# A change to a kernel

A Trainium2 kernel in raw Bass. Each change is traced through the code before it is run; then its result is given, and at the end why.

## The inputs

From the reference program:

~~~python
D_MODEL = 1024
BATCH = 1
SEQ = 256
DEPTH = 2
D_FF = 2816
DN_HEADS = 4
DN_HEAD_DIM = 128
DN_KEY_DIM = DN_HEADS * DN_HEAD_DIM
DN_VAL_DIM = DN_HEADS * DN_HEAD_DIM
DN_CONV = 4
DN_CHUNK = 64
CV_CHANNELS = 512
CV_KERNEL = 31
MLA_HEADS = 4
MLA_Q_LORA = 384
MLA_KV_LORA = 256
MLA_NOPE = 128
MLA_ROPE = 64
MLA_V = 128
ATTN_BLOCK = 128
ROPE_THETA = 10000.0
N_BRANCHES = 3
DEEPNORM_ALPHA = (2 * DEPTH) ** 0.25
DEEPNORM_BETA = (8 * DEPTH) ** -0.25
NORM_EPS = 1e-5
IN_SIZES = (DN_KEY_DIM, DN_KEY_DIM, DN_VAL_DIM, DN_VAL_DIM, DN_HEADS, DN_HEADS,
            2 * CV_CHANNELS, MLA_Q_LORA, MLA_KV_LORA, MLA_ROPE, N_BRANCHES * D_MODEL)
D_IN = sum(IN_SIZES)
N_MIXERS = 2
CONV_WIDTH = 3
ATTN_GROUPS = ((128, 1), (512, 4), (2048, 16))
N_GROUPS = len(ATTN_GROUPS)
HEADS_PER_GROUP = 5
HEAD_DIM = 64
ATTN_WIDTH = N_GROUPS * HEADS_PER_GROUP * HEAD_DIM
N_EXPERTS = 8
TOP_K = 2
D_FF_EXPERT = 2816
RMS_EPS = 1e-6
N_EVEN = (DEPTH + 1) // 2
N_ODD = DEPTH // 2
def setup_inputs(seed=0):
    out = dict(first_inputs(seed))
    for name, value in second_inputs(seed + 1).items():
        if name != "x":
            out[name + "_2"] = value
    return out
def setup_inputs(seed=0):
    import zlib
    import numpy as np
    out = dict(_drawn_inputs(seed))
    spreads = {}
    factors = {'b_gate': 8.0,
     'dn_a_log': 2.888,
     'dn_norm_w': 18.223,
     'cv_glu_b': 7.794,
     'cv_dw_b': 6.033,
     'cv_ln_g': 8.0,
     'cv_ln_b': 8.0,
     'cv_b_pw2': 4.579,
     'mla_q_norm_w': 8.0,
     'mla_kv_norm_w': 8.0}
    for name, (base, spread) in spreads.items():
        noise = np.random.default_rng([zlib.crc32(name.encode()), seed]).standard_normal(out[name].shape)
        drawn = base * np.exp(spread * noise) if base else spread * noise
        out[name] = jnp.asarray(drawn.astype(out[name].dtype))
    for name, factor in factors.items():
        out[name] = (out[name] * factor).astype(out[name].dtype)
    return out
~~~

## The kernel

This version passes the check below. Parts that the changes do not touch are left out, as marked.

~~~python
from contextlib import ExitStack
import numpy as np
import concourse.bass as bass
from concourse import mybir
F32 = mybir.dt.float32
F32R = mybir.dt.float32r
I32 = mybir.dt.int32
ALU = mybir.AluOpType
ACT = mybir.ActivationFunctionType
AX = mybir.AxisListType
P = 128
SEQ, D, DEPTH = 256, 1024, 2
TT = SEQ // P
KD = D // P
# ... lines 15 to 29 left out
PANEL = 512
GATE_PANELS = 3 * D // PANEL
AH, AD, AG, AJ = 15, 64, 3, 5
AW = AH * AD
# ... lines 34 to 49 left out
PI_SAFE = 3.1415925
MIXER_PANELS = (
    [("qkv", [("w_in", 0, D, PANEL * i, PANEL)]) for i in range(3)]
    + [("glu", [("w_in", 0, D, C_GLU + PANEL * i, PANEL)]) for i in range(2)]
    + [("z", [("w_in", 0, D, C_Z, 520)]),
       ("lora", [("w_in", 0, D, C_CQ, PANEL)]),
       ("lora", [("w_in", 0, D, C_CQ + PANEL, C_GATE - C_CQ - PANEL)])]
    + [("gate", [("w_in", 0, D, C_GATE + PANEL * i, PANEL)]) for i in range(GATE_PANELS)]
    + [("cv_out", [("cv_w_pw2", 0, CV, 0, D)]),
       ("dn_out", [("dn_w_o", 0, HEADS * HD, 0, D)]),
       ("mla_up", [("mla_w_uq", 0, QL, 0, HEADS * (NOPE + ROPE)), ("mla_w_ukv", 0, KVL, 0, HEADS * (NOPE + VD))]),
       ("mla_out", [("mla_w_o", 0, HEADS * VD, 0, D)]),
       ("out", [("w_out", 0, D // 2, 0, D)]),
       ("out", [("w_out", D // 2, D // 2, 0, D)])])
SECOND_PANELS = (
    [("conv_in", [("conv_w_in_2", 0, D, PANEL * i, PANEL)]) for i in range(6)]
    + [("conv_out", [("conv_w_out_2", 0, D // 2, 0, D)]), ("conv_out", [("conv_w_out_2", D // 2, D // 2, 0, D)])]
    + [("qk", [("attn_w_qkv_2", 0, D, PANEL * i, min(PANEL, 2 * AW - PANEL * i))]) for i in range(4)]
    + [("v", [("attn_w_qkv_2", 0, D, 2 * AW + 480 * i, 480)]) for i in range(2)]
    + [("attn_out", [("attn_w_o_2", 0, PANEL, 0, D)]),
       ("attn_out", [("attn_w_o_2", PANEL, 384, 0, D), ("attn_w_o_2", 896, 64, 0, D)])])
assert len(MIXER_PANELS) == MIX_USES
COLUMN_USES, ROW_USES = (1, 2, 3, 4, 8, 9, 10, 11, 12, 13), (5, 6)
SPLIT_USES = sorted(COLUMN_USES + ROW_USES)
# ... lines 74 to 86 stand in the diff
    return DEPTH * SECOND_LAYER + 16 * sum(u <= use and u % 2 == use % 2 for u in SECOND_SPLIT)
GATHERED, X_READY = second_half_landed(18), second_half_landed(19)
E_WIDTH, E_STEPS = 512, 6
E_LOADS = 3 * E_STEPS
E_START = (512, 0, 1024, 1536, 2048, 2560)
E_WORDS = KD * E_WIDTH
E_AT = (2 * DEPTH + 1) * NS
E_BASE = E_AT + 1
E_TURNED = 4 * (DEPTH * 3 + 4)
E_ORDER = ["g1", "u1", "d0", "g2", "u2", "d1", "g3", "u3", "d2", "g4", "u4", "d3", "g5", "u5", "d4", "g0", "d5", "u0"]
E_SLOT = dict(g1=0, u1=1, d0=2, g2=3, u2=0, d1=1, g3=2, u3=3, d2=0, g4=1, u4=2, d3=3, g5=0, u5=4, d4=1, d5=5, g0=2, u0=3)
E_AFTER = dict(g1="u5", u1="d4", d0="g0", g2="u0", u2="g1", d1="u1", g3="d0", u3="g2", d2="u2", g4="d1", u4="g3", d3="u3",
               g5="d2", u5="d2", d4="g4", d5="d5", g0="u4", u0="d3")
E_NARROW = ("g5", "u5", "d5")
def expert_cols(s):
    return min(E_WIDTH, FF - s * E_WIDTH)
def load_number(name):
    return 3 + E_ORDER.index(name)
def slot_loads(name):
    own = [m for m in E_ORDER if E_SLOT[m] == E_SLOT[name]]
    return len(own), own.index(name)
PANEL_WORDS = max(sum(-(-rows // P) * cols for _, rows, cols in [(m, r, c) for m, _, r, _, c in pieces])
                  for _, pieces in MIXER_PANELS + SECOND_PANELS)
def landed(use):
    return 16 * sum(len(MIXER_PANELS[u][1]) for u in range(use % 2, use + 1, 2))
LANDED_LAYER = [landed(MIX_USES - 2), landed(MIX_USES - 1)]
def landed_second(use):
    return DEPTH * LANDED_LAYER[use % 2] + 16 * sum(len(SECOND_PANELS[u][1]) for u in range(use % 2, use + 1, 2))
E_IN = [16 * E_AT] * 3 + [16 * 2 * DEPTH * MOD_UNITS] + [landed_second(len(SECOND_PANELS) - 2), landed_second(len(SECOND_PANELS) - 1)]
assert len(SECOND_PANELS) % 2 == 0
def build(nc, a, out):
    with ExitStack() as ctx:
# ... lines 119 to 122 left out
        def v3(tile, at, *dims):
            n = int(np.prod(dims))
            piece = tile[:, at:at + n]
            if len(dims) == 1:
                return piece
            names = "abcd"[:len(dims)]
            return piece.rearrange(f"p ({' '.join(names)}) -> p {' '.join(names)}", **dict(zip(names, dims)))
# ... lines 130 to 141 left out
        HT = sb("HT", [P, KD, SEQ])
# ... lines 143 to 177 left out
        banks = ctx.enter_context(nc.psum_tensor("banks", [P, 8, 512], F32))
# ... lines 179 to 187 left out
        def expert_shape(name):
            cols = expert_cols(int(name[1]))
            return (cols // P, D) if name[0] == "d" else (KD, cols)
# ... lines 191 to 255 left out
        conv_x, attn_x = parts(12288, 2048, KD, SEQ), parts(13824, 2048, KD, SEQ)
        a_v = v3(arena, 0, TT, AW)
        a_qk = v3(arena, 2048, TT, 2 * AW)
        a_rot = v3(arena, 5888, TT, 2 * AW)
# ... lines 260 to 263 left out
        a_o = v3(arena, 19584, TT, AW)
        a_oT = v3(arena, 9728, KD, SEQ)
        a_t = v3(mod_sum, 0, 2, AW)
        a_t2 = v3(mod_unit, 0, 2, AW)
# ... lines 268 to 314 left out
        panel_used = sem("panel_used")
# ... lines 316 to 319 left out
        pair_done, pair_taken = sem("pair_done"), sem("pair_taken")
# ... lines 321 to 354 left out
        slots_taken, scattered, sum_done = sem("slots_taken"), sem("scattered"), sem("sum_done")
        half_high, half_low, half_used, mix_low = weigh_turned, weigh_taken, slots_taken, weigh_ready
# ... lines 357 to 361 left out
        def expert_done(i, name, before=False):
            return i * E_LOADS + load_number(name) + 1 - (E_LOADS if before else 0)
        def expert_half(i, name, h, before=False):
            return E_BASE + expert_done(i, name, before) * 2 - 1 + h
        def mix_half(q):
            use, h = SPLIT_USES[q // 2], q % 2
            if use in ROW_USES:
                cols = 520 if use == 5 else PANEL
                return [v3(t[use % 2], 0, KD, cols)[:, 4 * h:4 * h + 4, 0:512] for t in (panel, panel_rest)] + [v3(mix_high, q % 3 * 2048, 4, 512)]
            return [v3(t[use % 2], 0, KD, PANEL)[:, :, h * SEQ:(h + 1) * SEQ] for t in (panel, panel_rest)] + [v3(mix_high, q % 3 * 2048, KD, SEQ)]
        def second_part(use, h):
            name, (piece,) = SECOND_PANELS[use]
            cols = piece[4]
            q = 2 * SECOND_SPLIT.index(use) + h
            if name == "conv_in":
                return [v3(t[use % 2], 0, KD, cols)[:, :, h * SEQ:(h + 1) * SEQ] for t in (panel, panel_rest)] + [v3(mix_high, q % 3 * 2048, KD, SEQ)]
            return [v3(t[use % 2], 0, KD, cols)[:, 4 * h:4 * h + 4, :] for t in (panel, panel_rest)] + [v3(mix_high, q % 3 * 2048, 4, cols)]
        def second_high_count(use, h):
            return HIGHS + stage_of(use) + 2 * SECOND_SPLIT.index(use) + h + 1
        def second_low_count(use, h):
            return LOWS + 2 * SECOND_SPLIT.index(use) + h + 1
# ... lines 383 to 387 left out
        def _(sp):
# ... lines 389 to 429 left out
            def panel_load(pieces, use, parity, l=None):
                sp.wait_ge(panel_used, use + 1)
                at = 0
                for name, r0, nr, c0, cols in pieces:
                    k = -(-nr // P)
                    src = a[name][bass.ds(l, 1), r0:r0 + nr, c0:c0 + cols] if l is not None else a[name][0:1, r0:r0 + nr, c0:c0 + cols]
                    if nr % P:
                        dst = panel[parity][0:nr, at:at + cols]
                        src = src.rearrange("o p n -> p (o n)")
                    else:
                        dst = v3(panel[parity], at, k, cols)
                        src = src.rearrange("o (k p) n -> p (o k) n", p=P)
                    sp.dma_start(dst, src).then_inc(panel_in[parity], 16)
                    at += k * cols
            def split_load(pieces, use, l):
                name, r0, nr, c0, cols = pieces[0]
                src = a[name][bass.ds(l, 1), r0:r0 + nr, c0:c0 + cols].rearrange("o (k p) n -> p (o k) n", p=P)
                dst = v3(panel[use % 2], 0, KD, cols)
                for h, landed_half in enumerate((panel_in, panel_in_second)):
                    if use in COLUMN_USES and use - 2 in COLUMN_USES:
                        sp.wait_ge(pair_done, l * 22 + (2 * (use - 2) + h + 1 if use < 8 else 2 * (use - 2) + h - 5))
                    else:
                        sp.wait_ge(panel_used, l * MIX_USES + use + 1)
                    part_of = (lambda t: t[:, 4 * h:4 * h + 4, :]) if use in ROW_USES else (lambda t: t[:, :, h * SEQ:(h + 1) * SEQ])
                    sp.dma_start(part_of(dst), part_of(src)).then_inc(landed_half[use % 2], 16)
            def second_split_load(piece, use):
                name, r0, nr, c0, cols = piece
                src = a[name][0:1, r0:r0 + nr, c0:c0 + cols].rearrange("o (k p) n -> p (o k) n", p=P)
                dst = second_part(use, 0)[0], second_part(use, 1)[0]
                for h, landed_half in enumerate((panel_in, panel_in_second)):
                    if use - 2 not in SECOND_SPLIT:
                        sp.wait_ge(panel_used, DEPTH * MIX_USES + use + 1)
# ... lines 462 to 468 stand in the diff
                sp.dma_start(row_g[:], row(a[which + "_g"][bass.ds(l, 1), :])).then_inc(norm_in, 16)
                sp.dma_start(row_b[:], row(a[which + "_b"][bass.ds(l, 1), :])).then_inc(norm_in, 16)
            def param_loads(l):
                def to(at, n, name, pat, **kw):
                    sp.dma_start(rows[at:at + n, 0, :], a[name][bass.ds(l, 1)].rearrange(pat, **kw)).then_inc(param_in, 16)
                to(ROW_GATE, 24, "b_gate", "o (b p) -> (o b) p", p=P)
                to(ROW_CONV, 48, "dn_conv_w", "o j (b p) -> (o j b) p", p=P)
                to(ROW_GLU, 8, "cv_glu_b", "o (b p) -> (o b) p", p=P)
                to(ROW_DWB, 4, "cv_dw_b", "o (b p) -> (o b) p", p=P)
                to(ROW_LNG, 4, "cv_ln_g", "o (b p) -> (o b) p", p=P)
                to(ROW_LNB, 4, "cv_ln_b", "o (b p) -> (o b) p", p=P)
                to(ROW_PW, 8, "cv_b_pw2", "o (b p) -> (o b) p", p=P)
                to(ROW_QN, QB, "mla_q_norm_w", "o (b p) -> (o b) p", p=P)
                to(ROW_KVN, KVB, "mla_kv_norm_w", "o (b p) -> (o b) p", p=P)
                sp.dma_start(rows[0:TAPS * CB, 1, :],
                             a["cv_dw_w"][bass.ds(l, 1)].rearrange("o j (b p) -> (o j b) p", p=P)).then_inc(param_in, 16)
                sp.dma_start(norm_row[:], row(a["dn_norm_w"][bass.ds(l, 1), :])).then_inc(param_in, 16)
                sp.dma_start(head_rows[:, 0:HEADS], row(a["dn_a_log"][bass.ds(l, 1), :])).then_inc(param_in, 16)
                sp.dma_start(head_rows[:, HEADS:], row(a["dn_dt_bias"][bass.ds(l, 1), :])).then_inc(param_in, 16)
            sp.dma_start(H[:], a["x"][0].rearrange("(t p) d -> p t d", p=P)).then_inc(setup_in, 16)
            sp.dma_start(rows[0:96, 0, :], a["mod_b_2"].rearrange("i j (b p) -> (i j b) p", p=P)).then_inc(setup_row, 16)
            sp.dma_start(rows[96:128, 0, :], a["norm_g_2"].rearrange("i j (b p) -> (i j b) p", p=P)).then_inc(setup_row, 16)
            sp.dma_start(rows[0:8, 1, :], a["c_2"].rearrange("o (b p) -> (o b) p", p=P)).then_inc(setup_row, 16)
            sp.dma_start(rows[8:32, 1, :], a["conv_w_2"][0].rearrange("j (b p) -> (j b) p", p=P)).then_inc(setup_row, 16)
# ... lines 493 to 496 left out
            with sp.Fori(0, DEPTH) as l:
# ... lines 498 to 511 left out
                sp.wait_ge(pair_done, l * 22 + 22)
                ffn_loads(of_layer("ffn2_w_gate", l), of_layer("ffn2_w_up", l), of_layer("ffn2_w_down", l), n + NS,
                          (mod[:, 1].rearrange("o (k p) n -> p (o k) n", p=P), l * 2 + 1), lambda: norm_loads("ln3", l))
            for use, (name, pieces) in enumerate(SECOND_PANELS):
                if use in SECOND_SPLIT:
# ... lines 517 to 521 left out
            first = [a[name][0, 0:1].rearrange("o (k p) n -> p (o k) n", p=P) for name in ("moe_w_gate_2", "moe_w_up_2")]
            c = slice(E_START[0], E_START[0] + E_WIDTH)
            sp.wait_ge(panel_used, 2 + DEPTH * MIX_USES + len(SECOND_PANELS))
            for h, landed_half in enumerate((expert_in, expert_in_second)):
                sp.dma_start(half_of(expert_tile("g0"), h), half_of(first[0], h)[:, :, c]).then_inc(landed_half[E_SLOT["g0"]], 16)
            sp.wait_ge(grow_done, 4)
            for h, landed_half in enumerate((expert_in, expert_in_second)):
                sp.dma_start(half_of(expert_tile("u0"), h), half_of(first[1], h)[:, :, c]).then_inc(landed_half[E_SLOT["u0"]], 16)
# ... lines 530 to 618 left out
        mm = nc.tensor.matmul
# ... lines 620 to 622 left out
        def split_mm(out, w, x, start, stop):
            mm(out, w[0], x[0], start=start, stop=False)
            mm(out, w[0], x[1], start=False, stop=False)
            return mm(out, w[1], x[0], start=False, stop=stop)
        def ffn_in(bank, weights):
            for f in range(FB):
                for k in range(KD):
                    last = split_mm(banks[:, bank, f * SEQ:(f + 1) * SEQ], [w[:, k, f * P:(f + 1) * P] for w in weights],
# ... lines 631 to 640 left out
        def down_block(units, weights, f, t, start, stop):
            for c in range(2):
                last = split_mm(banks[:, 2 * t + c, :], [u[:, f, t * P:(t + 1) * P] for u in units],
                                [w[:, f, c * 512:(c + 1) * 512] for w in weights], start, stop)
            return last
        def ffn_down_last(pe, n):
            for t in range(TT):
                for s, units, weights in ((NS - 2, unit_parts, down_parts), (NS - 1, last_unit_parts, last_down_parts)):
# ... lines 649 to 651 left out
                    for f in range(FB):
                        last = down_block(units, weights, f, t, False, s == NS - 1 and f == FB - 1)
                    if t == TT - 1:
                        last.then_inc(down_done, 1)
                    elif s == NS - 1:
                        last.then_inc(tile_done, 1)
        def ffn_down(pe, n, s, first=False, final=False, units=unit_parts, weights=down_parts, width=SEQ):
            pe.wait_ge(down_low, n + s + 2)
            pe.wait_ge(act_ready, n + s + 1)
            for f in range(FB):
                for t in range(width // P):
                    last = down_block(units, weights, f, t, first and f == 0, final and f == FB - 1)
            last.then_inc(down_done, 1)
        def ffn_pe(pe, n, f):
# ... lines 666 to 670 left out
            ffn_down(pe, n, 0, first=True)
# ... lines 672 to 685 left out
        def expert_in_pe(pe, i, name, bank, skipped=0):
            w = expert_parts(name)
            cols = expert_cols(int(name[1]))
            for h in range(2):
                pe.wait_ge(expert_lo, expert_half(i, name, h))
                for k in range(KD // 2 * h, KD // 2 * (h + 1)):
                    last = split_mm(banks[:, bank, 0:cols], [v[:, k, :] for v in slot_x_parts], [v[:, k, :] for v in w], k == 0, k == KD - 1)
# ... lines 693 to 704 left out
        def expert_down_pe(pe, i, s, step, skipped=0):
# ... lines 706 to 708 left out
            def block(f, c):
                return split_mm(banks[:, c, :], [u[:, f, :] for u in slot_unit_parts], [v[:, f, c * 512:(c + 1) * 512] for v in w],
# ... lines 711 to 726 left out
        def expert_pe(pe, i, final=False):
# ... lines 728 to 751 left out
            pe.wait_ge(slots_taken, SLOTS_TAKEN + i + 1)
# ... lines 753 to 778 left out
        def panel_high(act, n, s, landed_, done, tile, weights, high):
            act.wait_ge(landed_, (n + s) * 16 + 16)
            act.wait_ge(done, n + s + 1)
            for half in halves(tile):
                act_fn(weights[0][:, half, :], tile[:, half, :], ACT.Copy).then_inc(high, 1)
# ... lines 784 to 799 left out
        def x_high_act(act, x=x_parts, width=SEQ):
            for half in halves(HT):
                act_fn(x[0][:, half, :], HT[:, half, 0:width], ACT.Copy).then_inc(x_high, 1)
# ... lines 803 to 841 left out
        def expert_act(act, i, weigh_act, gathered_act, slots_act, last=False):
# ... lines 843 to 876 left out
        def ht_act(act, before, t):
            for half in range(2):
                act.wait_ge(turned, before + 2 * t + half + 1)
                act_fn(HT[:, 4 * half:4 * half + 4, t * P:(t + 1) * P],
# ... lines 881 to 886 left out
        def mod_vec(dve, m, j, cols):
            dve.wait_ge(mod_in, (m * MOD_UNITS + j) * 16 + 16)
            ts(mod_sum[:, cols], mod_w[:, 0, :], misc_col[:, 0:1], None, ALU.mult)
            for k in range(1, KD):
                dve.drain()
                stt(mod_sum[:, cols], mod_w[:, k, :], misc_col[:, k:k + 1], mod_sum[:, cols], ALU.mult, ALU.add)
            dve.drain().then_inc(mod_used, 1)
        def panel_low(dve, n, s, high, tile, weights, low):
            for i, half in enumerate(halves(tile)):
                dve.wait_ge(high, (n + s) * 2 + i + 1)
                last = tt(weights[1][:, half, :], tile[:, half, :], weights[0][:, half, :].bitcast(F32), ALU.subtract)
# ... lines 898 to 904 left out
        def x_low_vec(dve, f, x=x_parts, width=SEQ):
            for i, half in enumerate(halves(HT)):
                dve.wait_ge(x_high, f * 2 + i + 1)
                tt(x[1][:, half, :], HT[:, half, 0:width], x[0][:, half, :].bitcast(F32), ALU.subtract).then_inc(x_low, 1)
# ... lines 909 to 917 left out
        def ffn_vec(dve, n, m=None):
            def step(s, final=False):
# ... lines 920 to 923 left out
                elif m is not None:
# ... lines 925 to 956 left out
        def expert_vec(dve, i, last=False):
# ... lines 958 to 998 left out
        def mixer_pe(pe, l):
            def panel_ready(use):
                pe.wait_ge(panel_in[use % 2], l * LANDED_LAYER[use % 2] + landed(use))
                return panel[use % 2]
            def pair_bank(i):
                if i >= 4:
                    pe.wait_ge(pair_taken, l * 23 + i - 3)
                return banks[:, 4 + i % 4, :]
            def half_ready(q):
                pe.wait_ge(half_low, l * MIX_HALVES + q + 1)
                return mix_half(q)[:0:-1]
            def projection(use, first_pair):
                for j in range(2):
                    weights = half_ready(2 * SPLIT_USES.index(use) + j)
                    bank = pair_bank(first_pair + j)
                    for half in range(2):
                        for k in range(KD):
                            last = split_mm(bank[:, half * SEQ:(half + 1) * SEQ], [w[:, k, half * P:(half + 1) * P] for w in weights],
                                            [v[:, k, :] for v in x_parts], k == 0, k == KD - 1)
                    last.then_inc(pair_done, 1)
                    if j == 1:
                        pe.drain().then_inc(panel_used, 1)
# ... lines 1021 to 1027 left out
            def project_tile(tile, j, t):
                for half in range(2):
                    c = (2 * j + half) * P
                    for k in range(KD):
                        last = mm(banks[:, 4 + j, half * SEQ + t * P:half * SEQ + (t + 1) * P], tile[:, k, c:c + P],
                                  HT[:, k, t * P:(t + 1) * P], start=k == 0, stop=k == KD - 1)
# ... lines 1034 to 1039 left out
            first_panel = v3(panel_ready(0), 0, KD, PANEL)
# ... lines 1041 to 1046 left out
            project_tile(first_panel, 0, 1).then_inc(pair_done, 1)
            project_tile(first_panel, 1, 1).then_inc(pair_done, 1)
            pe.drain().then_inc(panel_used, 1)
            pe.wait_ge(mix_low, l + 1)
# ... lines 1051 to 1054 left out
            def row_halves(use, bank):
                for h in range(2):
                    weights = half_ready(2 * SPLIT_USES.index(use) + h)
                    for t in range(TT):
                        for j in range(4):
                            k = 4 * h + j
                            last = split_mm(banks[:, bank + t, :], [v[:, k, t * P:(t + 1) * P] for v in x_parts],
                                            [w[:, j, :] for w in weights], k == 0, k == KD - 1)
                    last.then_inc(half_used, 1)
# ... lines 1064 to 1066 left out
            tile = v3(panel_ready(5), 0, KD, 520)
            for t in range(TT):
                for k in range(KD):
                    mm(small_bank[:, 8 * t:8 * t + 8], HT[:, k, t * P:(t + 1) * P], tile[:, k, 512:520],
                       start=k == 0, stop=k == KD - 1)
            pe.drain().then_inc(panel_used, 1)
            row_halves(6, 2)
            pe.drain().then_inc(panel_used, 1)
            tile = v3(panel_ready(7), 0, KD, 192)
            for t in range(TT):
                for k in range(KD):
                    last = mm(small_bank[:, 16 + 192 * t:208 + 192 * t], HT[:, k, t * P:(t + 1) * P], tile[:, k, :],
                              start=k == 0, stop=k == KD - 1)
            last.then_inc(lora_done, 1)
            pe.drain().then_inc(panel_used, 1)
            pe.wait_ge(pair_taken, l * 23 + 10)
# ... lines 1083 to 1159 left out
            pe.wait_ge(pair_taken, l * 23 + 23)
# ... lines 1161 to 1186 left out
            cv_tile = v3(panel_ready(14), 0, CB, D)
# ... lines 1188 to 1213 left out
            pe.drain().then_inc(panel_used, 1)
# ... lines 1215 to 1220 left out
            tile = v3(panel_ready(15), 0, HEADS, D)
# ... lines 1222 to 1224 left out
            pe.drain().then_inc(panel_used, 1)
# ... lines 1226 to 1232 left out
            tile = panel_ready(16)
# ... lines 1234 to 1256 left out
            pe.drain().then_inc(panel_used, 1)
# ... lines 1258 to 1290 left out
            tile = v3(panel_ready(17), 0, HEADS, D)
# ... lines 1292 to 1294 left out
            pe.drain().then_inc(panel_used, 1)
            for i in range(2):
                tile = v3(panel_ready(18 + i), 0, 4, D)
# ... lines 1298 to 1307 left out
            pe.drain().then_inc(panel_used, 2)
# ... lines 1309 to 1313 left out
        def mixer_act(act, l):
# ... lines 1315 to 1318 left out
            def high(q):
# ... lines 1320 to 1324 left out
                if 11 <= q < 15:
                    act.wait_ge(half_used, l * 4 + q - 10)
                elif q > 2:
                    act.wait_ge(pair_done, l * 22 + (q if q < 11 else q - 4))
                raw_, _, dst = mix_half(q)
                copy(dst, raw_).then_inc(half_high, 1)
            def gate_pair(i):
                act.wait_ge(pair_done, l * 22 + (i if i < 19 else 22))
                for half in range(2):
                    b = 2 * (i - 11) + half
                    dst = HT[:, b - KD, :] if KD <= b < 2 * KD else gates[:, b, :]
                    last = act_fn(dst, banks[:, 4 + i % 4, half * SEQ:(half + 1) * SEQ], ACT.Sigmoid,
                                  bias=pcol[:, ROW_GATE + b:ROW_GATE + b + 1])
                last.then_inc(pair_taken, 1)
            act.drain()
            copy(x_parts[0], HT[:]).then_inc(half_high, 1)
# ... lines 1341 to 1345 left out
            for i in range(6):
                act.wait_ge(pair_done, l * 22 + i + 1)
                copy(raw[:, 2 * i:2 * i + 2, 4:260], banks[:, 4 + i % 4, :].rearrange("p (a b) -> p a b", a=2)).then_inc(pair_taken, 1)
# ... lines 1349 to 1351 left out
            for i in range(6, 10):
                act.wait_ge(pair_done, l * 22 + i + 1)
# ... lines 1354 to 1358 left out
                last.then_inc(pair_taken, 1)
# ... lines 1360 to 1371 left out
            copy(lora[:, :, 512:704], banks[:, 6, 16:400].rearrange("p (t c) -> p t c", t=TT)).then_inc(pair_taken, 1)
# ... lines 1373 to 1495 left out
        def mixer_vec(dve, l):
# ... lines 1497 to 1500 left out
            def low(first, last):
                for q in range(first, last):
                    raw_, rest, high = mix_half(q)
                    dve.wait_ge(half_high, l * MIX_SPLITS + q + 2)
                    tt(rest, raw_, high.bitcast(F32), ALU.subtract).then_inc(half_low, 1)
            dve.wait_ge(half_high, l * MIX_SPLITS + 1)
            tt(x_parts[1], HT[:], x_parts[0].bitcast(F32), ALU.subtract).then_inc(mix_low, 1)
# ... lines 1508 to 1534 left out
            dve.wait_ge(pair_taken, l * 23 + 6)
# ... lines 1536 to 1547 left out
            dve.wait_ge(pair_taken, l * 23 + 10)
            tt(glu_pad[:, :, 32:32 + SEQ], glu_a, glu_s, ALU.mult)
            def taps(first, last):
                for j in range(first, last):
# ... lines 1552 to 1656 left out
            for i in range(5):
# ... lines 1658 to 1667 left out
                elif i < 4:
# ... lines 1669 to 1688 left out
            for c in range(4):
# ... lines 1690 to 1705 left out
                for half in range(2):
                    b = 2 * c + half
                    last = stt(merged[:, b, :], banks[:, 4 + c, half * SEQ:(half + 1) * SEQ], pcol[:, ROW_PW + b:ROW_PW + b + 1],
                               HT[:, b, :], ALU.add, ALU.mult)
# ... lines 1710 to 1774 left out
        PAIRS, TAKEN = DEPTH * 22, DEPTH * 23
        @block.tensor
        def _(pe):
            for s in (gate_done, up_done, down_done):
                pe.drain().then_inc(s, 1)
            pe.drain().then_inc(panel_used, 2)
# ... lines 1781 to 1791 left out
                mixer_pe(pe, l)
                turn_h(pe, l * 6 + 4, fill=4)
                spin(0, 2)
                ffn_pe(pe, n + NS, l * 2 + 1)
                pe.wait_ge(norm_done, l * 6 + 7)
                mod_pe(pe, l * 2 + 1, banks[:, 0, 0:24]).then_inc(mod_col_done, 1)
            def norm_pe(j):
                spin(5, (4, 4, 4, 4)[j])
                for t in range(TT):
                    pe.wait_ge(norm_done, 2 * (NORMS + 1 + j) + t + 1)
                    for q in range(4):
                        for half in range(2):
                            b = 2 * q + half
                            last = turn(banks[:, 4 + q, half * SEQ + t * P:half * SEQ + (t + 1) * P], x_norm[:, t, b * P:(b + 1) * P])
                        if t == TT - 1:
                            last.then_inc(turned, 1)
                pe.wait_ge(diag_ready, j + 1)
                for i in range(2):
                    last = mm(banks[:, i, :], ones[:], diag[:, 4 * i:4 * i + 4, :].rearrange("p b c -> p (b c)"), start=True, stop=True)
                last.then_inc(grow_done, 1)
                pe.wait_ge(ht_ready, 4 * (DEPTH + 1 + j))
                pe.wait_ge(grow_ready, j + 1)
            def panel_ready(use):
                pe.wait_ge(panel_in[use % 2], landed_second(use))
# ... lines 1816 to 1840 stand in the diff
            pe.wait_ge(conv_ready, 1)
            for i in range(2):
                tile = v3(panel_ready(6 + i), 0, 4, D)
                for t in range(TT):
                    for k in range(4):
                        for c in range(2):
                            last = mm(banks[:, 2 * t + c, :], conv_o[:, 4 * i + k, t * P:(t + 1) * P], tile[:, k, c * 512:(c + 1) * 512],
                                      start=i == 0 and k == 0, stop=i == 1 and k == 3)
                    if i == 1 and t == 0:
                        last.then_inc(tile_done, 1)
            pe.drain().then_inc(mix_done, 1)
            pe.drain().then_inc(panel_used, 2)
            norm_pe(1)
# ... lines 1854 to 1870 stand in the diff
                for half in range(2):
                    b = 2 * (q % 4) + half
                    n = min(P, AW - b * P)
                    c = (q // 4) * AW + b * P
                    for t in range(TT):
                        last = turn(banks[0:n, q, half * SEQ + t * P:half * SEQ + (t + 1) * P], a_rot[:, t, c:c + n])
                last.then_inc(a_turned, 1)
            pe.wait_ge(a_qk_ready, 8)
            for h in range(AH):
                if h >= 8:
                    pe.wait_ge(a_masked, h - 7)
                r, b = slice((h % 2) * AD, (h % 2 + 1) * AD), h // 2
                mm(banks[:, h % 8, 0:P], a_qT[r, b, 0:P], a_kT[r, b, 0:P], start=True, stop=True)
                mm(banks[:, h % 8, P:3 * P], a_qT[r, b, P:], a_kT[r, b, :], start=True, stop=True).then_inc(a_scored, 1)
            pe.wait_ge(a_masked, AH)
            spin(0, 8)
            for h in range(AH + 1):
                if h < AH:
                    pe.wait_ge(a_exp, h + 1)
                    if h >= 4:
                        pe.wait_ge(a_pT_ready, h - 3)
                    for i in range(3):
                        last = turn(banks[:, 4 + h % 4, i * P:(i + 1) * P], a_s[:, h, i * P:(i + 1) * P])
                    last.then_inc(a_pT_done, 1)
# ... lines 1895 to 1904 left out
            for q in range(4):
                for half in range(2):
                    b = 2 * q + half
                    n = min(P, AW - b * P)
# ... lines 1909 to 1912 left out
            tiles = [v3(panel_ready(14 + i), 0, 4, D) for i in range(2)]
            for t in range(TT):
                for k in range(KD):
                    n = min(P, AW - k * P)
# ... lines 1917 to 1922 left out
            pe.drain().then_inc(panel_used, 2)
            norm_pe(3)
            for t in range(TT):
                for k in range(KD):
                    last = mm(banks[:, 6, t * NE:(t + 1) * NE], HT[:, k, t * P:(t + 1) * P], router[:, k, :], start=k == 0, stop=k == KD - 1)
# ... lines 1928 to 1948 left out
        def _(act):
# ... lines 1950 to 1978 left out
            def norm_act(j, high=False):
                rms_act(j)
                for q in range(4):
                    act.wait_ge(turned, 4 * (NORMS + j) + q + 1)
                    for half in range(2):
                        b = 2 * q + half
                        last = act_fn(HT[:, b, :], banks[:, 4 + q, half * SEQ:(half + 1) * SEQ], ACT.Identity,
                                      scale=mod_scale[:, b:b + 1], bias=mod_col[:, 24 * j + b:24 * j + b + 1])
                    last.then_inc(ht_ready, 1)
                    if high and q % 2:
                        half = halves(HT)[q // 2]
                        act.drain()
                        act_fn(x_parts[0][:, half, :], HT[:, half, :], ACT.Copy).then_inc(x_high, 1)
                act.wait_ge(grow_done, j + 1)
                for i in range(2):
                    last = act_fn(gate_row[:, i * 512:(i + 1) * 512], banks[:, i, :], ACT.Copy)
                last.then_inc(grow_ready, 1)
            def second_x(stage, x):
                act.drain()
                act_fn(x[0], HT[:], ACT.Copy).then_inc(half_high, 1)
            def second_high(use, h):
                q = 2 * (use - 1 if use < 8 else use - 9) + h
                if h == 0:
                    act.wait_ge(panel_in[use % 2], landed_second(use))
                else:
                    act.wait_ge(panel_in_second[use % 2], second_half_landed(use))
                if q > 2 and use < 8:
                    act.wait_ge(pair_done, PAIRS + q)
                elif q > 2:
                    act.wait_ge(half_used, HALVES_USED + q - 2)
# ... lines 2009 to 2035 stand in the diff
                act_fn(dst[:, 6, :], banks[:, bank, 0:SEQ], ACT.Copy)
                return act_fn(dst[0:AW % P, 7, :], banks[0:AW % P, bank, SEQ:], ACT.Copy)
            for q in range(8):
                act.wait_ge(a_turned, q + 1)
                blocks_act(a_qT if q < 4 else a_kT, q, q % 4).then_inc(a_qk_ready, 1)
            act.wait_ge(a_max, 1)
            act_fn(a_up, a_up, ACT.Exp)
            for h in range(AH):
                for t in range(TT):
                    i = t * AH + h
                    s = a_s[:, h, 0:P] if t == 0 else a_s[:, h, P:]
                    act_fn(s, s, ACT.Exp, scale=A_SCALE, bias=a_neg[:, i:i + 1], accum_out=a_sum[:, i:i + 1])
                act.drain().then_inc(a_exp, 1)
            for q in range(4):
                act.wait_ge(a_oT_done, q + 1)
                blocks_act(a_oT, 4 + q, q).then_inc(a_oT_ready, 1)
            norm_act(3)
            act.wait_ge(route_exp, 1)
            act_fn(r_exp, r_exp, ACT.Exp).then_inc(route_exp, 1)
            def gathered_act(i):
                act.wait_ge(gathered, GATHERED + i + 1)
                for b in range(KD):
                    last = act_fn(HT[:, b, 0:P], banks[:, 6 + b // 4, (b % 4) * P:(b % 4 + 1) * P], ACT.Identity,
# ... lines 2059 to 2082 left out
        def _(dve):
# ... lines 2084 to 2112 left out
                    dve.wait_ge(std_ready, (NORMS + j) * TT + t + 1)
                    nc.vector.reciprocal(spread[:, t, 1:2], spread[:, t, 0:1])
                    dve.drain()
                    ts(x_norm[:, t, :], H[:, t, :], spread[:, t, 1:2], None, ALU.mult).then_inc(norm_done, 1)
            def residual(j, src, tile=None, whole=None):
                dve.wait_ge(grow_ready, j + 1)
                if j + 1 < 4:
                    norm_start(j + 1)
                for t in range(TT):
                    if t == 0 and tile is not None:
                        dve.wait_ge(tile_done, tile)
                    if t == 1 and whole is not None:
                        dve.wait_ge(*whole)
                    tt(ffn_tmp[:], src[:, t, :], gate_row[:], ALU.mult)
                    dve.drain()
                    tt(H[:, t, :], H[:, t, :], ffn_tmp[:], ALU.add)
                    dve.drain().then_inc(var_ready, 1)
            def second_x_low(stage, x):
                dve.wait_ge(half_high, HIGHS + 2 * SECOND_SPLIT.index(STAGE_FIRST[stage]) + stage + 1)
                tt(x[1], HT[:], x[0].bitcast(F32), ALU.subtract).then_inc(mix_low, 1)
            def second_low(use, h):
                raw_, rest, high = second_part(use, h)
                dve.wait_ge(half_high, second_high_count(use, h))
                tt(rest, raw_, high.bitcast(F32), ALU.subtract).then_inc(half_low, 1)
# ... lines 2137 to 2144 stand in the diff
                nc.vector.tensor_reduce(hot, ident[:].rearrange("p (m r) -> p r m", r=r), AX.X, ALU.add)
                dve.drain()
                ts(hot, hot, 1.0, -MASKED, ALU.subtract, ALU.mult)
                dve.drain()
                nc.vector.tensor_copy(band[:, g, :, :].rearrange("p i (m r) -> p (i m) r", r=r),
# ... lines 2150 to 2158 stand in the diff
                dve.wait_ge(pair_done, PAIRS + 8 + i + 1)
                tt(v_pad[:, two, 4:260], banks[:, 4 + i, :].rearrange("p (a b) -> p a b", a=2), c_conv[:, two, :], ALU.mult)
                for j in range(3):
                    dve.drain()
                    for b in (2 * i, 2 * i + 1):
                        w = misc_col[:, 8 + 8 * j + b:9 + 8 * j + b]
                        if j == 0:
                            ts(conv_o[:, b, :], v_pad[:, b, 2:2 + SEQ], w, None, ALU.mult)
                        else:
# ... lines 2168 to 2175 stand in the diff
            gate_vec(dve, FFN2, 0)
            x_low_vec(dve, FFNS - 1)
# ... lines 2178 to 2185 stand in the diff
                sin = sine[:, 1, t:t + 1, :].to_broadcast([P, 2 * AH, HALF])
                p0, p1, p2, p3 = [x.rearrange("p (h c) -> p h c", c=HALF) for x in (a_t[:, 0, :], a_t[:, 1, :], a_t2[:, 0, :], a_t2[:, 1, :])]
                x1, x2 = src[:, :, 0:HALF], src[:, :, HALF:]
                dve.drain()
                tt(p0, x1, cos, ALU.mult)
                tt(p1, x2, sin, ALU.mult)
                tt(p2, x2, cos, ALU.mult)
                tt(p3, x1, sin, ALU.mult)
                dve.drain()
                tt(dst[:, :, 0:HALF], p0, p1, ALU.subtract)
                tt(dst[:, :, HALF:], p2, p3, ALU.add).then_inc(a_rotated, 1)
            dve.wait_ge(setup_done, 1)
            for h in range(AH):
                dve.wait_ge(a_scored, h + 1)
                tt(a_s[:, h, :], banks[:, h % 8, 0:3 * P], band[:, h // AJ, :, :].rearrange("p i c -> p (i c)"), ALU.add).then_inc(a_masked, 1)
            dve.drain()
            nc.vector.tensor_reduce(a_neg[:, 0:AH], a_s[:, :, 0:P], AX.X, ALU.max)
            nc.vector.tensor_reduce(a_neg[:, AH:], a_s[:, :, P:], AX.X, ALU.max)
            dve.drain()
            ts(a_neg, a_neg, -A_SCALE, None, ALU.mult)
            dve.drain()
            for t in range(TT):
                own = a_neg[:, t * AH:(t + 1) * AH]
                low = a_low[:, t * AJ:(t + 1) * AJ]
# ... lines 2210 to 2384 left out
~~~

## The check

Each version is built for the chip and then run in the instruction-level simulator with its race detector on. The run must end, and the outputs must be finite and agree with the reference within bounds. A version can fail by a data race, a semaphore race, a deadlock, NaN or inf, wrong values, a read of memory that it has not written, or a refusal by the build. The simulator fills memory that was never written with NaN and refuses most reads of bytes that still belong to an earlier tile.

## Change 1, to the kernel above

~~~diff
--- before.py
+++ after.py
@@ -74,13 +74,13 @@
 MIX_HALVES = 2 * len(SPLIT_USES)
 MIX_SPLITS = MIX_HALVES + 1
 SECOND_LAYER = 16 * len(SPLIT_USES) // 2
-SECOND_SPLIT = (1, 2, 3, 4, 5)
-STAGE_FIRST = (1,)
+SECOND_SPLIT = (9, 10, 11, 12, 13)
+STAGE_FIRST = (9,)
 SECOND_HALVES = 2 * len(SECOND_SPLIT)
 HIGHS, LOWS, X_LOWS = DEPTH * MIX_SPLITS, DEPTH * MIX_HALVES, DEPTH
 WEIGH_TURNED, WEIGH_TAKEN, WEIGH_READY = HIGHS + SECOND_HALVES + len(STAGE_FIRST), LOWS + SECOND_HALVES, X_LOWS + len(STAGE_FIRST)
 HALVES_USED = DEPTH * 4
-SLOTS_TAKEN = HALVES_USED + 0
+SLOTS_TAKEN = HALVES_USED + 10
 def stage_of(use):
     return sum(first <= use for first in STAGE_FIRST)
 def second_half_landed(use):
@@ -462,7 +462,7 @@
                     elif use < 8:
                         sp.wait_ge(pair_done, DEPTH * 22 + 2 * (use - 2) + h + 1)
                     else:
-                        sp.wait_ge(half_used, HALVES_USED + 2 * (use - 11) + h + 1)
+                        sp.wait_ge(half_used, HALVES_USED + 2 * (use - 11) + (2 if use == 13 else h + 1))
                     part_of = src[:, :, h * SEQ:(h + 1) * SEQ] if use < 8 else src[:, 4 * h:4 * h + 4, :]
                     sp.dma_start(dst[h], part_of).then_inc(landed_half[use % 2], 16)
             def norm_loads(which, l):
@@ -1816,25 +1816,16 @@
                 return panel[use % 2]
             norm_pe(0)
             for use in range(6):
-                if use == 0:
-                    tile = v3(panel_ready(use), 0, KD, PANEL)
-                if use == 1:
-                    pe.wait_ge(mix_low, X_LOWS + stage_of(use))
+                tile = v3(panel_ready(use), 0, KD, PANEL)
                 for j in range(2):
                     i = 2 * use + j
-                    if use:
-                        pe.wait_ge(half_low, second_low_count(use, j))
-                        weights = second_part(use, j)[:0:-1]
                     if i >= 4:
                         pe.wait_ge(pair_taken, TAKEN + i - 3)
                     for half in range(2):
                         c = (2 * j + half) * P
                         for k in range(KD):
-                            dst = banks[:, 4 + i % 4, half * SEQ:(half + 1) * SEQ]
-                            if use:
-                                last = split_mm(dst, [w[:, k, half * P:(half + 1) * P] for w in weights], [v[:, k, :] for v in conv_x], k == 0, k == KD - 1)
-                            else:
-                                last = mm(dst, tile[:, k, c:c + P], HT[:, k, :], start=k == 0, stop=k == KD - 1)
+                            last = mm(banks[:, 4 + i % 4, half * SEQ:(half + 1) * SEQ], tile[:, k, c:c + P], HT[:, k, :],
+                                      start=k == 0, stop=k == KD - 1)
                     last.then_inc(pair_done, 1)
                 pe.drain().then_inc(panel_used, 1)
             spin(0, 4)
@@ -1854,17 +1845,31 @@
             spin(2, 1)
             ffn_pe(pe, FFN2, FFNS - 1)
             norm_pe(2)
-            for i in range(12):
-                use, t = 8 + i // 2, i % 2
-                cols = min(PANEL, 2 * AW - PANEL * (i // 2)) if i < 8 else AW // 2
-                tile = v3(panel_ready(use), 0, KD, cols)
-                if i >= 4:
-                    pe.wait_ge(pair_taken, TAKEN + 8 + i - 3)
+            tile = v3(panel_ready(8), 0, KD, PANEL)
+            for t in range(TT):
                 for k in range(KD):
-                    last = mm(banks[:, 4 + i % 4, 0:cols], HT[:, k, t * P:(t + 1) * P], tile[:, k, :], start=k == 0, stop=k == KD - 1)
+                    last = mm(banks[:, 4 + t, :], HT[:, k, t * P:(t + 1) * P], tile[:, k, :], start=k == 0, stop=k == KD - 1)
                 last.then_inc(pair_done, 1)
-                if t == 1:
-                    pe.drain().then_inc(panel_used, 1)
+            pe.drain().then_inc(panel_used, 1)
+            pe.wait_ge(mix_low, X_LOWS + stage_of(9))
+            for use in range(9, 14):
+                first = 2 * (use - 8)
+                cols = SECOND_PANELS[use][1][0][4]
+                if first >= 4:
+                    pe.wait_ge(pair_taken, TAKEN + 8 + first - 2)
+                for h in range(2):
+                    pe.wait_ge(half_low, second_low_count(use, h))
+                    weights = second_part(use, h)[:0:-1]
+                    for t in range(TT):
+                        for j in range(4):
+                            k = 4 * h + j
+                            last = split_mm(banks[:, 4 + (first + t) % 4, 0:cols], [v[:, k, t * P:(t + 1) * P] for v in attn_x],
+                                            [w[:, j, :] for w in weights], k == 0, k == KD - 1)
+                        if h == 1 and t == 0:
+                            last.then_inc(pair_done, 1)
+                    last.then_inc(half_used, 1)
+                pe.drain().then_inc(pair_done, 1)
+                pe.drain().then_inc(panel_used, 1)
             pe.wait_ge(a_rotated, TT)
             pe.wait_ge(pair_taken, TAKEN + 8 + 12)
             for q in range(8):
@@ -2009,27 +2014,29 @@
                 raw_, _, high = second_part(use, h)
                 act_fn(high, raw_, ACT.Copy).then_inc(half_high, 1)
             norm_act(0)
-            second_x(0, conv_x)
-            second_high(1, 0)
-            second_high(1, 1)
             for i in range(8):
                 act.wait_ge(pair_done, PAIRS + i + 1)
                 dst = b_conv if i < 4 else c_conv
                 act_fn(dst[:, 2 * (i % 4):2 * (i % 4) + 2, :], banks[:, 4 + i % 4, :].rearrange("p (a b) -> p a b", a=2), ACT.Copy).then_inc(pair_taken, 1)
-                if i:
-                    second_high(1 + (i + 1) // 2, (i + 1) % 2)
-            second_high(5, 1)
             act.wait_ge(mix_done, DEPTH + 1)
             gate_act(act, FFN2, 0)
             norm_act(1, True)
             ffn_act(act, FFN2)
             norm_act(2)
+            second_x(1, attn_x)
+            for q in range(3):
+                second_high(9 + q // 2, q % 2)
             for i in range(12):
                 act.wait_ge(pair_done, PAIRS + 12 + i + 1)
                 use, t = i // 2, i % 2
                 cols = min(PANEL, 2 * AW - PANEL * use) if i < 8 else AW // 2
                 dst = a_qk[:, t, use * PANEL:use * PANEL + cols] if i < 8 else a_v[:, t, (use - 4) * cols:(use - 3) * cols]
                 act_fn(dst, banks[:, 4 + i % 4, 0:cols], ACT.Copy).then_inc(pair_taken, 1)
+                if i == 1:
+                    second_high(10, 1)
+                elif t == 1 and use < 4:
+                    second_high(use + 10, 0)
+                    second_high(use + 10, 1)
             def blocks_act(dst, bank, q):
                 if q < 3:
                     return act_fn(dst[:, 2 * q:2 * q + 2, :], banks[:, bank, :].rearrange("p (a b) -> p a b", a=2), ACT.Copy)
@@ -2137,8 +2144,6 @@
             dve.drain().then_inc(var_ready, TT)
             norm_start(0)
             norm_vec(0)
-            second_x_low(0, conv_x)
-            second_low(1, 0)
             for g in (1, 2):
                 r = DILATIONS[g]
                 hot = mod_unit[:, KD * P + 16 * g:KD * P + 16 * g + r]
@@ -2150,9 +2155,6 @@
                                       hot.rearrange("p (o r) -> p o r", o=1).to_broadcast([P, 3 * P // r, r]))
             dve.drain().then_inc(angle_ready, 1)
             nc.vector.memset(v_pad[:, :, 0:4], 0.0)
-            for q in range(1, 9):
-                second_low(1 + q // 2, q % 2)
-            dve.drain()
             dve.wait_ge(pair_taken, TAKEN + 8)
             for i in range(4):
                 two = slice(2 * i, 2 * i + 2)
@@ -2168,8 +2170,6 @@
                             stt(conv_o[:, b, :], v_pad[:, b, 2 + j:2 + j + SEQ], w, conv_o[:, b, :], ALU.mult, ALU.add)
                 dve.drain()
                 last = tt(conv_o[:, two, :], conv_o[:, two, :], b_conv[:, two, :], ALU.mult)
-                if i == 0:
-                    second_low(5, 1)
             last.then_inc(conv_ready, 1)
             residual(0, acc, NORMS + 1, (mix_done, DEPTH + 1))
             norm_vec(1)
@@ -2178,8 +2178,13 @@
             ffn_vec(dve, FFN2)
             residual(1, acc, NORMS + 2, (down_done, FFN2 + NS + 1))
             norm_vec(2)
+            second_x_low(0, attn_x)
+            for q in range(9):
+                second_low(9 + q // 2, q % 2)
             dve.wait_ge(pair_taken, TAKEN + 8 + 8)
             for t in range(TT):
+                if t:
+                    second_low(13, 1)
                 src = a_qk[:, t, :].rearrange("p (h c) -> p h c", c=AD)
                 dst = a_rot[:, t, :].rearrange("p (h c) -> p h c", c=AD)
                 cos = cosine[:, 1, t:t + 1, :].to_broadcast([P, 2 * AH, HALF])
~~~

### Trace

1. The hunks, in order.
 - Constants: `SECOND_SPLIT` becomes (9..13), `STAGE_FIRST` (9,), `SLOTS_TAKEN` HALVES_USED+10.
 - SP: the `half_used` wait in `second_split_load` takes +2 for both halves of use 13.
 - PE conv: all six uses go back to plain matmuls on `HT` and `panel`, banks 4-7.
 - PE attention: use 8 plain in banks 4, 5; uses 9-13 split, with `half_low`, `half_used`, `pair_done`, `pair_taken`, `attn_x`.
 - ACT: conv highs removed; `second_x(1, attn_x)` and ten highs added around the copies.
 - DVE: conv lows and one drain removed; `second_x_low(0, attn_x)` and ten lows added, (13,1) inside the rotary loop.

2. Do the constants still agree? `SECOND_HALVES` stays 10 and `STAGE_FIRST` keeps length 1, so the WEIGH bases are unchanged. PE now adds 2 x 5 = 10 to `half_used`, which is the same semaphore as `slots_taken`; +10 matches. `second_half_landed(18)` counts 10 and 12 (formerly 2, 4), `(19)` counts 9, 11, 13 (formerly 1, 3, 5): 32 and 48, unchanged. The per-layer 16*12/2 = 96 also fits six odd and six even split uses.

3. The two halves of a panel with different widths: can a load overwrite live data? Widths are 512 for uses 9 and 10, 384 for use 11 (1920-1536), 480 for 12 and 13.
 - Use 11: h0 is words 0-1536, inside use 9's h0 (0-2048), and waits +1. h1 is 1536-3072, touching both halves of use 9, and waits +2.
 - Use 12: h0 is 0-1920, inside use 10's h0, and waits +3. h1 is 1920-3840, touching both, and waits +4.
 - Use 13: h0 is 0-1920, reaching into use 11's h1 (1536-3072); the new expression gives 2*2+2 = 6 for both halves, which is use 11's second `half_used`.
 PE increments `half_used` on the last matmul of a half, and the Trainium skill's TensorE page states that matmuls complete in program order. Each such matmul follows `half_low`, hence the ACT and DVE reads of the raw words. `panel_rest` has the same geometry and is written only after the high that waited for the load, so it inherits the order.

4. `mix_high` slots q%3, 2048 words each: 4*512 = 2048 fits. High q>2 waits `HALVES_USED + q - 2`; q=3 waits +1, the use of q=0 in the same slot; q=5 waits +3; q=9 waits +7, the use of q=6. DVE's read of the old high precedes that PE use through `half_low`.

5. Landing waits. `landed_second(9)` counts one 16 per odd use, and a split use puts h0 on `panel_in`, h1 on `panel_in_second`, so h0 and `second_half_landed` for h1 match. Could a later load meet an earlier wait? Load 11 follows `half_used` +1, which follows ACT's wait for use 9, h0. Closed; load 15 waits for `panel_used` through use 13. The dispatch lines 517 to 521 are left out.

6. Deadlock, by running the queues. ACT: `second_x` (HIGHS+1), (9,0), (9,1), (10,0). Use 10's load needs use 8 finished on PE. Use 8 needs only `norm_pe(2)`, satisfied by `norm_act(2)`, and its panel, so it proceeds.
 - DVE lows follow in the same order; `second_high_count(9,0)` = HIGHS+2, and `second_x_low` waits HIGHS+1. PE waits `mix_low` X_LOWS+1.
 - ACT i=0, 1 take `pair_done` 13, 14. Then (10,1), q=3, needs +1: PE use 9 h0 (first=2, banks 6, 7, no `pair_taken` wait) supplies it.
 - After i=3: (11,0) needs +2, (11,1) needs +3. PE use 10 waits TAKEN+8+2, met by i=0, 1, and its h0 needs only (10,0). Available.
 - After i=5: (12,0) needs +4, (12,1) needs +5. PE use 11 waits TAKEN+8+4, met by i=2, 3.
 - After i=7: (13,0) needs +6, (13,1) needs +7. PE use 12 waits TAKEN+8+6, met by i=4, 5.
 - i=8..11 need uses 12 and 13. PE use 13 waits TAKEN+8+8, met by i=7.
 DVE's nine lows end with (13,0), issued after i=7; then the `pair_taken` +8+8 wait is already met, tile 0 is rotated, and (13,1) follows. PE needs (13,1) only for use 13 h1. No cycle.

7. PSUM. Uses 9-13 keep two groups open across h, in banks 4+(first+t)%4, which are different banks. `start` is k==0 only on the first of the three products, `stop` at k==7, so no `first_mm` clears another group. `pair_done` for t=0 fires with that bank's last matmul, and PE then writes only the other bank while ACT copies. The drain supplies t=1. Reuse of a bank waits for both copies. Widths 384, 480 and 512 fit one bank.

8. Operand order in `split_mm`: stationary `attn_x` (high, low), moving `[:0:-1]` = (high, rest). The sum is xh*wh + xh*wl + xl*wh, the intended split. `[w[:, j, :]]` has four blocks per half and k = 4h+j. Output copies use the same cols, with 384 at i=6, 7.

9. What does `attn_x` overlap? It starts at word 13824 of `parts`, whose definition is left out. If both parts lie consecutively they end at 17920. `a_qk` ends at 5888, `a_rot` at 9728, `a_o` starts at 19584; the printed views written during the projections are disjoint. `a_s` needs 15*384 = 5760 words and may share these words, but it is written after `a_scored`, and those matmuls follow the last `attn_x` reader on PE. The places of `mix_high`, `panel_rest` and the sine tables are left out; `band` is written in the old code while `mix_high` and `panel_rest` are live, so those are distinct.

10. Removed waits. The conv PE reads `HT` after `norm_pe(0)` has waited for `ht_ready`, and `panel_ready(use)` covers uses 1 to 5; these uses now take the unsplit load if the left-out branch does what its condition says. The removed DVE drain stood after the `v_pad` memset; the first read of columns 2-3 still follows `dve.drain()` at j=0. `conv_ready` still hangs on the last `tt`, with drains between earlier ones.

11. `HT` feeds ACT's `second_x` after `act.drain()` and DVE after `half_high`; the next `HT` write by `norm_act(3)` comes after the whole attention. `half_used` is later raised as `slots_taken`, but only after attention, which follows PE's `pair_done` drains and so its +10.

12. Weighing. No fault was met in counts, halves, banks or queue order. The riskiest access is use 13's first-half load over use 11's second half, closed by `(2 if use == 13 else h + 1)`. What remains is aliasing of `attn_x` in lines not printed. The forecast is a pass.

Verdict before the run: it passes the check (chance of passing: 84 in 100).

### Result

The version passed the check. It also gave the right result on a Trainium2 chip.

## Why change 1 passed

A near version failed with a data race:

~~~text
RaceCondition: Single-core race (core 0)
WRITE(panel1) without proper synchronization with prior op READ(panel_rest1_51) which is PE instruction #10588, but this WRITE is only synchronized with PE instructions through #10574. The current op is SDMA packets on HWDGE queue of SP (qSPDynamicHW) engines 0,1,2,3,4,5,6,7,8,9,10,11,12,13,14,15 (#342 on engine 0).
Prior Instruction I-5732 :  PE Matmult out=[dt.float32@banks_set+3584:[[4096, 128], [1, 384]]] in=[dt.float32r@panel_rest1_51_set+1536:[[4352, 128], [1, 384]], dt.float32r@ffn_arena_49_set+14976:[[21552, 128], [1, 128]]] start_tensor_calc=False stop_tensor_calc=False tile_size=(128, 128) tile_position=(0, 0) 
[cut]
~~~

From that version to this one:

~~~diff
--- before.py
+++ after.py
@@ -463,5 +463,5 @@
                         sp.wait_ge(pair_done, DEPTH * 22 + 2 * (use - 2) + h + 1)
                     else:
-                        sp.wait_ge(half_used, HALVES_USED + 2 * (use - 11) + h + 1)
+                        sp.wait_ge(half_used, HALVES_USED + 2 * (use - 11) + (2 if use == 13 else h + 1))
                     part_of = src[:, :, h * SEQ:(h + 1) * SEQ] if use < 8 else src[:, 4 * h:4 * h + 4, :]
                     sp.dma_start(dst[h], part_of).then_inc(landed_half[use % 2], 16)
~~~

The easiest place to break is the load of use 13 over use 11 in the odd panel. Use 11 is 384 columns wide, so its second half holds words 1536 to 3072. Use 13 is 480 wide, so its first half is words 0 to 1920. They overlap in words 1536 to 1920.

The near version waited `2 * (use - 11) + h + 1`, which is 5 for that half: only use 11's first half. The message fits. The read at `panel_rest1_51_set+1536`, 384 wide into bank 7 (3584/512), is the second product of use 11's second half, t=1, j=0. It is the 14th matmul after the first half's last (12 for t=0, then 2), and 10588 − 10574 = 14. The write is named `panel1` and the read `panel_rest1_51`, so the two tensors likely share bytes; their allocation is left out.

The new expression gives 6, which PE raises on the last matmul of use 11's second half. The TensorE page of the Trainium skill says matmuls complete in program order, so every earlier read is done. In the starting kernel `SECOND_SPLIT` was (1, 2, 3, 4, 5), so this branch was never taken. The rule is the code's: wait for the last reader of every word overwritten.

The trace in hindsight. The forecast was right. Step 3 decided it: ranges 0-1920 and 1536-3072, and a wait of 6. Its one false phrase is that `panel_rest` "is written only after the high that waited for the load"; the message sets the `panel1` load's write against a `panel_rest1` read, so the load itself likely writes those bytes. The conclusion stands, since `half_used` follows PE's reads too. The other counts recompute as written. Steps 5 and 9 rested on left-out lines (the load dispatch, the places of `mix_high`, `panel_rest` and the sine tables); the pass settles them for the simulator, and the chip run gave the right result.

To carry over. When successive tiles loaded into one buffer differ in width, compute each half's word range and make the load wait for the last reader of every half it overlaps, not for the half of the same index.
